# A change to a kernel

A Trainium2 kernel in raw Bass. Each change is traced through the code before it is run; then its result is given, and at the end why.

## The inputs

From the reference program:

~~~python
D_MODEL = 1024
BATCH = 1
SEQ = 1024
DEPTH = 1
GRID_W = 64
CTX_LEN = 256
EPS = 1e-6
ROPE_THETA = 10000.0
Q_BLOCK = 128
BRANCH_WIDTH = D_MODEL // 2
N_BRANCH = 3
DA_HEADS = 4
DA_V_DIM = BRANCH_WIDTH // DA_HEADS
DA_QK_DIM = DA_V_DIM // 2
POOL_WINDOWS = (2, 4, 8, 16)
POOL_GROUPS = 4
POOL_GROUP = BRANCH_WIDTH // POOL_GROUPS
WA_HEAD_DIM = 64
WA_HEADS = BRANCH_WIDTH // WA_HEAD_DIM
WA_KV_HEADS = 2
WA_GROUP = WA_HEADS // WA_KV_HEADS
WA_WINDOW = 128
WA_BLOCK = 128
D_FF = ((8 * D_MODEL + 3 * 256 - 1) // (3 * 256)) * 256
IN_SPLITS = (
    DA_HEADS * 2 * DA_QK_DIM,
    DA_HEADS * 2 * DA_QK_DIM,
    DA_HEADS * DA_V_DIM,
    BRANCH_WIDTH,
    WA_HEADS * WA_HEAD_DIM,
    WA_KV_HEADS * WA_HEAD_DIM,
    WA_KV_HEADS * WA_HEAD_DIM,
    N_BRANCH * D_MODEL,
)
kernel_name = 'hybrid_diffattn_pool_swa_adaln_block'
_drawn_inputs = setup_inputs
def setup_inputs(seed: int = 0) -> dict:
    key = jax.random.key(seed)
    ks = jax.random.split(key, 17)
    def nrm(k, shape, s):
        return jax.random.normal(k, shape, jnp.float32) * s
    return {
        'x': nrm(ks[0], (BATCH, SEQ, D_MODEL), 1.0),
        'c': nrm(ks[1], (BATCH, D_MODEL), 1.0),
        'ctx': nrm(ks[2], (BATCH, CTX_LEN, D_MODEL), 1.0),
        'c_ctx': nrm(ks[3], (D_MODEL,), 1.0),
        'w_ada': nrm(ks[4], (DEPTH, D_MODEL, 6 * D_MODEL), 0.5 * D_MODEL ** -0.5),
        'b_ada': nrm(ks[5], (DEPTH, 6 * D_MODEL), 0.02),
        'norm_g': 1.0 + nrm(ks[6], (DEPTH, 4, D_MODEL), 0.02),
        'w_in': nrm(ks[7], (DEPTH, D_MODEL, IN_WIDTH), D_MODEL ** -0.5),
        'da_lambda': nrm(ks[8], (DEPTH, 4, DA_QK_DIM), 0.1),
        'da_subln_g': 1.0 + nrm(ks[9], (DEPTH, DA_V_DIM), 0.02),
        'pool_w': nrm(ks[10], (DEPTH, POOL_GROUPS, POOL_GROUP, POOL_GROUP), POOL_GROUP ** -0.5),
        'pool_scale': 1.0 + nrm(ks[11], (DEPTH, BRANCH_WIDTH), 0.02),
        'wa_sink': nrm(ks[12], (DEPTH, WA_HEADS), 0.5),
        'w_branch': nrm(ks[13], (DEPTH, N_BRANCH, BRANCH_WIDTH, D_MODEL), BRANCH_WIDTH ** -0.5),
        'w_out': nrm(ks[14], (DEPTH, D_MODEL, D_MODEL), D_MODEL ** -0.5),
        'w_ffn_in': nrm(ks[15], (DEPTH, D_MODEL, 2 * D_FF), D_MODEL ** -0.5),
        'w_ffn_out': nrm(ks[16], (DEPTH, D_FF, D_MODEL), D_FF ** -0.5),
    }
def setup_inputs(seed=0):
    import zlib
    import numpy as np
    out = dict(_drawn_inputs(seed))
    spreads = {}
    factors = {'norm_g': 4.145, 'da_lambda': 5.024, 'da_subln_g': 8.0, 'pool_scale': 8.0, 'wa_sink': 8.0}
    for name, (base, spread) in spreads.items():
        noise = np.random.default_rng([zlib.crc32(name.encode()), seed]).standard_normal(out[name].shape)
        drawn = base * np.exp(spread * noise) if base else spread * noise
        out[name] = jnp.asarray(drawn.astype(out[name].dtype))
    for name, factor in factors.items():
        out[name] = (out[name] * factor).astype(out[name].dtype)
    return out
~~~

## The kernel

This version passes the check below. Parts that the changes do not touch are left out, as marked.

~~~python
import math
from contextlib import ExitStack
import numpy as np
import concourse.bass as bass
from concourse import mybir
F32 = mybir.dt.float32
F32R = mybir.dt.float32r
BF16 = mybir.dt.bfloat16
ALU = mybir.AluOpType
ACT = mybir.ActivationFunctionType
AX = mybir.AxisListType
P = 128
D = 1024
SEQ = 1024
CTX = 256
TOK = SEQ + CTX
KC = D // P
TL = SEQ // P
TT = TOK // P
HALF = 512
# ... lines 21 to 24 left out
HD = 64
# ... lines 26 to 40 left out
KH = KC // 2
def parts_product(pe, out, stat, mov, first, last, onto=False):
    (sh, sl), (mh, ml) = stat, mov
    pe.matmul(out, sh, mh, start=first, stop=False, skip_group_check=onto)
    pe.matmul(out, sh, ml, start=False, stop=False, skip_group_check=onto)
    return pe.matmul(out, sl, mh, start=False, stop=last, skip_group_check=onto)
class Chain:
    def __init__(self, eng, sem, base=0):
        self.eng, self.sem, self.base, self.n = eng, sem, base, 0
    def did(self, ins):
        ins.then_inc(self.sem, 1)
        self.n += 1
    def settle(self):
        self.eng.wait_ge(self.sem, self.base + self.n)
    def link(self, ins):
        self.did(ins)
        self.settle()
def wide_product(pe, outs, stat, movs, first, last):
    sh, sl = stat
    for out, (mh, ml) in zip(outs, movs):
        pe.matmul(out, sh, mh, start=first, stop=False)
        pe.matmul(out, sh, ml, start=False, stop=False)
    for out, (mh, ml) in zip(outs, movs):
        mm = pe.matmul(out, sl, mh, start=False, stop=last)
# ... lines 65 to 70 left out
def mixer_in(nc, sem, banks, io, keep):
    h_hi, h_lo, ident, neg_lam, sub_g = (keep[n] for n in ("h_hi", "h_lo", "ident", "neg_lam", "sub_g"))
# ... lines 73 to 78 left out
    PAIRS = "ggrgrururgrgr" + "g" * 7
    NP = len(PAIRS)
    order = {kind: [p for p in range(NP) if PAIRS[p] == kind] for kind in "gru"}
    before = lambda kinds, p: sum(PAIRS[i] in kinds for i in range(p))
    assert [len(order[k]) for k in "gru"] == [12, 6, 2]
    with ExitStack() as ctx:
# ... lines 85 to 88 left out
        xt = [over(4096 * c, f"xt{c}", [P, 4, D]) for c in range(2)]
        xt.append(xt[0])
        ada = [piece(room, 4096 + 1024 * j) for j in range(4)] + [over(4096 + 1024 * j, f"ada{j}", [P, KC, P])[:] for j in range(4)]
        k_set = lambda j, at: (over(at, f"kw_hi{j}", [P, KC, P], F32R), over(at + 1024, f"kw_lo{j}", [P, KC, P], F32R),
# ... lines 93 to 95 left out
        v_hi, v_lo = (over(5120 * j, n, [P, KC, 2 * VW], F32R) for j, n in enumerate(("v_hi", "v_lo")))
# ... lines 97 to 99 left out
        kw_hi, kw_lo, kw_raw = zip(*k_sets)
# ... lines 101 to 123 left out
        xr = [room[:, 2048 + 1024 * j:3072 + 1024 * j] for j in range(2)]
        x_hi = [room[:, 4096 + 1024 * j:5120 + 1024 * j].bitcast(F32R) for j in range(2)]
        cos, sin = room[:, 6144:7168], room[:, 7168:8192]
        SWAP = [d ^ 1 for d in range(32)]
        LATE = [14, 15, 16, 17]
        late_w = [piece(room, at) for at in (0, 1024, 6144, 7168)]
        late_acc = room[:, 2048:4096]
        late_in, late_used, late_out = [sem(f"pr_late{j}") for j in range(4)], sem("pr_late_used"), sem("pr_late_out")
        cond, econd, silu = sb("cond", [P, 2, KC]), sb("econd", [P, 2, KC]), sb("silu", [P, KC, 2])
        ada_b, norm_g = sb("ada_b", [P, 48]), sb("norm_g", [P, 4, KC])
# ... lines 134 to 136 left out
        rows = spare[0:2, 512:1024].rearrange("p (a n) -> p a n", a=2)
        row_bank = lambda k: banks[(6, 7, 2, 3)[k % 4]]
# ... lines 139 to 144 stand in the diff
        turned, full_ready, hi_ready, dve = sem("in_turned"), sem("in_full"), sem("in_hi"), sem("in_dve")
        lo_ready = [sem(f"in_lo{j}") for j in range(2)]
# ... lines 147 to 150 left out
        kh_ready, kl_ready, kc_done, kc_hi, kc_lo = (sem(f"in_{n}") for n in ("kh", "kl", "kc_done", "kc_hi", "kc_lo"))
        kc_out = [sem(f"in_kc_out{j}") for j in range(2)]
        kq_done, kq_copied = sem("in_kq_done"), sem("in_kq_copied")
        t1_sum, t3_sum, t2_sum, t4_sum = (sem(f"in_{n}_sum") for n in ("t1", "t3", "t2", "t4"))
# ... lines 155 to 158 left out
        c11, c12, c21, c22, sigmoids = sem("pr_c11"), sem("pr_c12"), sem("pr_c21"), sem("pr_c22"), sem("pr_sig")
        ost_out, rope_out = [sem(f"pr_ost_out{j}") for j in range(2)], [sem(f"pr_rope_out{j}") for j in range(2)]
# ... lines 161 to 167 stand in the diff
                return [(0, 0)]
            if p and PAIRS[p - 1] == "r":
# ... lines 170 to 172 left out
        def parted(p):
            return tiles_of(p)[:1] + (tiles_of(p - 1)[1:] if p else [])
        def place(rt):
            if rt == 0:
                return 12
            n, j = divmod(rt - 1, 2)
            return n + 4 * j if n < 4 else 8 + 2 * (n - 4) + j
# ... lines 180 to 196 stand in the diff
            sp.dma_start(xt[1][:], xv[:, 4:8, :]).then_inc(x_in[1], 16)
            sp.wait_ge(turned, 8)
            sp.dma_start(xt[2][:, 0:2, :], cv).then_inc(x_in[2], 16)
# ... lines 200 to 203 left out
            def load_k(j):
                src = io["w_kw"] if j == 4 else io["w_pairs"][j, 1]
                sp.dma_start(kw_raw[j][:], src).then_inc(kw_in[j], 16)
# ... lines 207 to 222 left out
                store_v(t)
            sp.wait_ge(v_done, TT)
# ... lines 225 to 235 stand in the diff
            sp.wait_ge(kq_done, 2)
            load_raw(1)
            def store_rope(rt, s):
                sp.wait_ge(rx_lo, rt + 1)
                sp.dma_start(io["qk"][place(rt), 0, :, 0:SEQ], x_hi[s].bitcast(F32)).then_inc(rope_out[s], 16)
                sp.dma_start(io["qk"][place(rt), 1, :, 0:SEQ], xr[s]).then_inc(rope_out[s], 16)
            for p in range(NP):
                if p + 2 < NP:
                    sp.wait_ge(w_lo_ready, PRODUCTS * (p + 1))
                    load_raw(p + 2)
                for rt, s in sorted(parted(p)):
                    store_rope(rt, s)
                if p in LATE:
                    first = 4 * LATE.index(p)
                    if first:
                        sp.wait_ge(late_used, first)
                    else:
                        sp.wait_ge(rx_ready, 1 + 2 * len(order["r"]))
                    for j in range(4):
                        sp.dma_start(late_w[j], io["w_ada"][3 * KC + first + j]).then_inc(late_in[j], 16)
                if p == LATE[-1] + 1:
                    sp.wait_ge(late_used, 2 * KC)
                    sp.dma_start(io["late"], late_acc).then_inc(late_out, 16)
                    sp.wait_ge(late_out, 16)
                    for j in range(2):
# ... lines 261 to 264 left out
                if PAIRS[p] != "r":
                    dst = io["gates"].rearrange("i m p n -> (i m) p n") if PAIRS[p] == "g" else io["u"]
                    first = 2 * before(PAIRS[p], p)
# ... lines 268 to 270 left out
                    sp.wait_ge(c12, p + 1)
                    sp.dma_start(dst[first], ost[:, 0:2, :].rearrange("p a n -> p (a n)")).then_inc(ost_out[0], 16)
# ... lines 273 to 275 left out
                    sp.wait_ge(c21, p + 1)
                    sp.dma_start(dst[first + 1], ost[:, 2:4, :].rearrange("p a n -> p (a n)")).then_inc(ost_out[1], 16)
            for j in range(2):
                sp.wait_ge(ost_out[j], 16 * before("gu", NP))
        @block.tensor
        def _(pe):
            def transposes(u):
                c, k = UN[u]
                pe.wait_ge(xn_ready, CH[c][-1] + 1)
                if u >= 2:
                    pe.wait_ge(full_ready, u - 1)
                for j in range(len(CH[c])):
                    mm = pe.transpose(banks[4 + u % 2][:, j * P:(j + 1) * P], xt[c][:, j, k * P:(k + 1) * P], ident[:])
                mm.then_inc(turned, 1)
            def turn_rows(k):
                pe.wait_ge(row_ready, k + 1)
# ... lines 292 to 302 stand in the diff
                                       start=(kk == 0), stop=(kk == KC - 1))
# ... lines 304 to 310 stand in the diff
                if t >= 2:
                    pe.wait_ge(v_copied, 2 * (t - 1))
                tok = slice(t * P, (t + 1) * P)
                for k in range(KC):
# ... lines 315 to 325 left out
                    if k in SPREAD.get(t, {}):
                        transposes(SPREAD[t][k])
            for j in range(5):
# ... lines 329 to 331 left out
                if j == 4:
                    pe.wait_ge(kc_lo, 1)
                for k in range(KC):
                    mm = parts_product(pe, banks[4 + j % 4][:, 0:CTX], (kw_hi[j][:, k, :], kw_lo[j][:, k, :]),
# ... lines 336 to 345 stand in the diff
            ONTO = (3, 5, 6)
            for p in range(NP):
                for i in range(PRODUCTS):
# ... lines 349 to 351 left out
                    if p == 1 and i == 0:
                        pe.wait_ge(kc_lo, 5)
                        pe.wait_ge(kq_copied, 2)
                    if p >= 2 and i in (0, 1, 2, 4):
                        pe.wait_ge({0: c11, 1: c12, 2: c21, 4: u2_ready}[i], p - 1)
# ... lines 357 to 359 left out
                    for k in range(KH):
                        if p == 0 and i in (1, 2, 4, 6):
                            pe.wait_ge(cut_lo[{1: "T1", 2: "T3", 4: "T2", 6: "T4"}[i]], k + 1)
                        mm = parts_product(pe, out, (w_hi[i][:, k, :], w_lo[i][:, k, :]), at_k(MOVING[i], k),
# ... lines 364 to 368 left out
        SUMS = {1: 2, 2: 1, 4: 3, 5: 4}
        @block.scalar
# ... lines 371 to 378 stand in the diff
                act.wait_ge(mean_ready, c + 1)
                act.activation(rs[:, a:b], ss[:, a:b], ACT.Sqrt).then_inc(rs_ready, 1)
            def modulate(u):
# ... lines 382 to 390 left out
                dst = ctx_full[k % 4] if c == 2 else hf[c][:, k, :]
                act.activation(dst, banks[4 + u % 2][:, 0:w], ACT.Identity, scale=A[:, k, i:i + 1],
                               bias=shift[:, k, i:i + 1]).then_inc(full_ready, 1)
            def values(t):
# ... lines 395 to 397 left out
                for n in range(2):
                    act.activation(v_st[t % 2][:, n * VW:(n + 1) * VW], banks[2 * (t % 2) + n][:, 0:VW], ACT.Copy).then_inc(v_copied, 1)
            def k_weight_hi(j):
                act.wait_ge(kw_in[j], 16)
                act.activation(kw_hi[j][:], kw_raw[j][:], ACT.Copy).then_inc(kh_ready, 1)
            def moving_hi(name, b, src, k):
                act.activation(at_k(b, k)[0] if b is not T4 else b[0][k],
                               src[:, k, :] if b is not T4 else src[:, k, :].rearrange("p (a n) -> p a n", a=2),
                               ACT.Copy).then_inc(cut_hi[name], 1)
            def k_context(j):
                act.wait_ge(kc_done, j + 1)
                if j == 0:
                    for s in range(2):
                        act.wait_ge(v_out[s], 16 * TT // 2)
                if j >= 2:
                    act.wait_ge(kc_out[j % 2], 16 * (j // 2))
                act.activation(kc_st[j % 2][:, 0, :].bitcast(F32R), banks[4 + j % 4][:, 0:CTX], ACT.Copy).then_inc(kc_hi, 1)
# ... lines 415 to 422 stand in the diff
            statistics(0)
            for u in range(0, 8):
                modulate(u)
            for k in range(KC):
                if k % 2 == 0:
                    act.wait_ge(wv_in[k // 2], 16)
                act.activation(v_hi[:, k, :], v_raw[:, k, :], ACT.Copy).then_inc(vh_ready, 1)
# ... lines 430 to 455 left out
            def weight_hi(p, i):
# ... lines 457 to 464 left out
                act.activation(w_hi[i], source(p, i), ACT.Copy).then_inc(w_hi_ready, 1)
            k_context(0)
            k_weight_hi(4)
            k_context(1)
            act.wait_ge(kc_done, 2)
# ... lines 470 to 485 stand in the diff
            for k in range(KH):
# ... lines 487 to 495 left out
            def first_product(p):
# ... lines 497 to 502 left out
                act.activation(t1, banks[4 * (p % 2)], ACT.Copy).then_inc(t1_ready, 1)
            def second_product(p):
# ... lines 505 to 507 left out
                act.activation(z[:], banks[4 * (p % 2) + 2], ACT.Copy).then_inc(p5_ready, 1)
            def upper_left(p):
                act.wait_ge(acc_done, p * PRODUCTS + 4)
                if PAIRS[p] == "r":
                    act.wait_ge(rope_out[0], 32 * (before("r", p) + 1))
                    act.activation(xr[0][:, 0:HALF], banks[4 * (p % 2)], ACT.Copy).then_inc(c11, 1)
                else:
                    act.wait_ge(ost_out[0], 16 * before("gu", p))
                    act.activation(ost[:, 0, :], banks[4 * (p % 2)], ACT.Sigmoid if PAIRS[p] == "g" else ACT.Copy).then_inc(c11, 1)
            def gate(p, done, part):
                if PAIRS[p] == "g":
                    act.wait_ge(done, p + 1)
                    act.activation(ost[:, part, :], ost[:, part, :], ACT.Sigmoid).then_inc(sigmoids, 1)
            def rope_hi(rt, s):
                act.wait_ge(rx_ready, rt + 1)
                if rt == 0:
                    act.wait_ge(cut_lo["T3"], KH)
                act.activation(x_hi[s], xr[s], ACT.Copy).then_inc(rx_hi, 1)
# ... lines 526 to 531 stand in the diff
                second_product(p)
                for rt, j in parted(p):
                    if j:
                        rope_hi(rt, j)
# ... lines 536 to 541 left out
                    weight_hi(p + 1, 3)
                    weight_hi(p + 1, 4)
# ... lines 544 to 553 stand in the diff
            src = ctx_full[k % 4] if c == 2 else hf[c][:, k, :]
            eng.wait_ge(hi_ready, u + 1)
            eng.tensor_tensor(h_lo[:, k, t0:t0 + w], src, h_hi[:, k, t0:t0 + w].bitcast(F32), ALU.subtract)\
               .then_inc(lo_ready[u % 2], 1)
        def moving_lo(eng, name, b, src, k):
            eng.wait_ge(cut_hi[name], k + 1)
            part = src[:, k, :].rearrange("p (a n) -> p a n", a=2) if b is T4 else src[:, k, :]
            eng.tensor_tensor(at_k(b, k)[1], part, at_k(b, k)[0].bitcast(F32), ALU.subtract).then_inc(cut_lo[name], 1)
        @block.gpsimd
        def _(pool):
# ... lines 564 to 566 left out
            def rope_cos(rt, s):
                if rt == 0:
                    pool.wait_ge(kq_copied, 2)
                    pool.wait_ge(table_in, 32)
                    pool.wait_ge(cut_lo["T2"], KH)
                else:
                    p = order["r"][(rt - 1) // 2]
                    pool.wait_ge(c21 if s else c11, p + 1)
                    pool.wait_ge(c22 if s else c12, p + 1)
                    pool.wait_ge(rx_ready, rt)
                pool.tensor_tensor(rot, xr[s], cos, ALU.mult).then_inc(rot_ready, 1)
# ... lines 578 to 584 left out
            pool.tensor_tensor(T3f, B22f, T3f, ALU.subtract).then_inc(t3_sum, 1)
# ... lines 586 to 593 left out
            for p in range(NP):
                more, roped = p + 1 < NP, tiles_of(p)
# ... lines 596 to 603 left out
        def _(v):
            ch = Chain(v, dve)
            def copy_rows(k):
                v.wait_ge(ada_used, 2 * k + 2)
                if k >= 2:
                    v.wait_ge(row_turned, k - 1)
                v.tensor_copy(rows[:, k % 2, :], row_bank(k)[0:2, 0:2 * P]).then_inc(row_ready, 1)
            def modulation(k):
                v.wait_ge(row_turned, k + 1)
                ps = row_bank(k)[:, 2 * P:2 * P + 4]
                v.tensor_scalar(shift[:, k, :], ps[:, 0:2], ada_b[:, k:k + 1], None, ALU.add).then_inc(ab_ready, 1)
                v.tensor_scalar(A[:, k, :], ps[:, 2:4], scale_b[:, k:k + 1], norm_g[:, 0, k:k + 1], ALU.add, ALU.mult)\
                 .then_inc(ab_ready, 1)
            def statistics(c):
                a, b = CH[c][0], CH[c][-1] + 1
                v.wait_ge(sq_done, b)
                v.tensor_scalar(ss[:, a:b], ss[:, a:b], 1.0 / D, EPS, ALU.mult, ALU.add).then_inc(mean_ready, 1)
                v.wait_ge(rs_ready, c + 1)
                ch.link(v.reciprocal(rs[:, a:b], rs[:, a:b]))
                for t in CH[c]:
                    v.tensor_scalar(xt[c][:, t - a, :], xt[c][:, t - a, :], rs[:, t:t + 1], None, ALU.mult).then_inc(xn_ready, 1)
            def unit(u):
                c, k = UN[u]
                w, t0 = len(CH[c]) * P, CH[c][0] * P
                src = ctx_full[k % 4] if c == 2 else hf[c][:, k, :]
                v.wait_ge(full_ready, u + 1)
                v.tensor_copy(h_hi[:, k, t0:t0 + w], src).then_inc(hi_ready, 1)
                if u % 2 == 0:
                    low_part(v, u)
            def k_weight_lo(j):
                v.wait_ge(kh_ready, j + 1)
                v.tensor_tensor(kw_lo[j][:], kw_raw[j][:], kw_hi[j][:].bitcast(F32), ALU.subtract).then_inc(kl_ready, 1)
            def k_context(j):
# ... lines 637 to 648 stand in the diff
                                             scale=1.0, scalar=0.0, op0=ALU.mult, op1=ALU.add,
                                             accum_out=lamd[:, i:i + 1])
            ins.then_inc(lam_dots, 1)
            v.wait_ge(lam_exp, 1)
# ... lines 653 to 665 stand in the diff
            statistics(1)
            for u in range(8, 16):
                unit(u)
# ... lines 669 to 671 left out
            for u in range(16, len(UN)):
                unit(u)
            def s13(p):
                left, right = raw[p % 2]
                v.wait_ge(raw_in[p % 2], 32 * (p // 2 + 1))
                if p:
                    v.wait_ge(w_lo_ready, p * PRODUCTS - 4)
                v.tensor_tensor(s3[:], left[:, 0:KH], right[:, 0:KH], ALU.subtract).then_inc(s_ready, 1)
                v.wait_ge(s_ready, p * 4 + 1)
                v.tensor_tensor(right[:, 0:KH], right[:, 0:KH], right[:, KH:KC], ALU.add).then_inc(s_ready, 1)
# ... lines 682 to 693 left out
            k_context(0)
            k_weight_lo(4)
# ... lines 696 to 711 stand in the diff
            for k in range(KH):
                moving_lo(v, "T2", T2, T1f, k)
# ... lines 714 to 717 left out
            def shared(p):
                v.wait_ge(acc_done, p * PRODUCTS + 5)
                v.wait_ge(t1_ready, p + 1)
                for done in (c22, c12, c21):
# ... lines 722 to 724 left out
            def target(p, row, half):
                if PAIRS[p] == "r":
                    v.wait_ge(rope_out[row], 32 * (before("r", p) + 1 - row))
                    return xr[row][:, half * HALF:(half + 1) * HALF]
# ... lines 729 to 737 left out
            def upper_right(p):
                v.wait_ge(acc_done, p * PRODUCTS + 6)
                v.tensor_tensor(target(p, 0, 1), u2, banks[4 * (p % 2) + 2], ALU.add).then_inc(c12, 1)
            def lower_left(p):
                v.wait_ge(acc_done, p * PRODUCTS + 7)
                v.tensor_tensor(target(p, 1, 0), u2, banks[4 * (p % 2) + 3], ALU.add).then_inc(c21, 1)
            def rope_swap(rt, s):
                if rt == 0:
                    v.wait_ge(kq_copied, 2)
                    v.wait_ge(table_in, 32)
                    v.wait_ge(cut_lo["T2"], KH)
                else:
                    p = order["r"][(rt - 1) // 2]
                    v.wait_ge(c21 if s else c11, p + 1)
                    v.wait_ge(c22 if s else c12, p + 1)
                    v.wait_ge(rx_ready, rt)
                ch.did(v.stream_shuffle(sw, xr[s], SWAP))
            def rope_sin():
                ch.settle()
                ch.did(v.tensor_tensor(sw, sw, sin, ALU.mult))
            def rope_sum(rt, s):
                ch.settle()
                v.wait_ge(rot_ready, rt + 1)
                v.tensor_tensor(xr[s], rot, sw, ALU.add).then_inc(rx_ready, 1)
# ... lines 762 to 794 stand in the diff
                        rope_lo(rt, j)
                if roped:
                    rope_sin()
                if more:
# ... lines 799 to 804 stand in the diff
                lower_right(p)
                if more:
                    s4(p + 1)
                if roped:
# ... lines 809 to 820 stand in the diff
    split = lambda tile, part: io["qk"][tile, part].rearrange("(s d) n -> d s n", d=HD)
    for part, a in ((0, 0), (1, HD)):
# ... lines 823 to 829 left out
def load_window_qk(io, sp, kv, buffers, landed):
    qs, k_st, k_sw = buffers
    k = io["qk"][12]
    for dst, a, part in ((k_st, 0, 0), (k_st, HD, 1), (k_sw, 0, 1), (k_sw, HD, 0)):
        for d0, s0, w in ((0, SEQ, CTX), (CTX, 0, SEQ)):
            sp.dma_start(dst[a:a + HD, d0:d0 + w].bitcast(F32), k[part, kv * HD:(kv + 1) * HD, s0:s0 + w]).then_inc(landed, 16)
    for n in range(2):
        for part, a in ((0, 0), (1, HD)):
            src = io["qk"][8 + 2 * kv + n, part].rearrange("(s d) n -> d s n", d=HD)
            sp.dma_start(qs[n][a:a + HD, :, 0:SEQ].bitcast(F32), src[:, :, 0:SEQ]).then_inc(landed, 16)
def diff(nc, sem, banks, io, keep):
    psum, ident, neg_lam, o, ss = keep["psum"], keep["ident"], keep["neg_lam"], keep["o"], keep["o_ss"]
# ... lines 842 to 844 left out
    with ExitStack() as ctx:
# ... lines 846 to 860 left out
        WW = SEQ + 2 * PAD
        G, PIECES, RING_P = len(POOL_WINDOWS), 2 * KC, 3
        upad, inv = sb("upad", [P, WW]), sb("inv", [P, SEQ])
        win = [sb(f"win{j}", [P, WW]) for j in range(2)]
        late_w = [sb(f"late_w{j}", [P, KC, P]) for j in range(RING_P)]
# ... lines 866 to 877 left out
        def slot(it, i, what):
            n = 3 * (i - LAG_TURN) + RING.index(what)
# ... lines 880 to 882 left out
        def _(sp):
            def load_piece(n):
                if n >= RING_P:
                    sp.wait_ge(piece_used, n - RING_P + 1)
                sp.dma_start(late_w[n % RING_P][:], io["w_ada"][2 * KC + n if n < KC else 4 * KC + n]).then_inc(piece_in[n % RING_P], 16)
# ... lines 888 to 910 left out
        def _(pool):
            ch = Chain(pool, pool_step)
            ch.did(pool.memset(upad[:, 0:PAD], 0.0))
            ch.link(pool.memset(upad[:, PAD + SEQ:], 0.0))
            for g, w in enumerate(POOL_WINDOWS):
                pool.wait_ge(u_in, 32 * (g + 1))
                src, width, step, i = upad, WW, 1, 0
                while step < w:
                    dst = win[i]
                    ch.link(pool.tensor_tensor(dst[:, 0:width - step], src[:, 0:width - step], src[:, step:width], ALU.add))
                    src, width, step, i = dst, width - step, 2 * step, 1 - i
# ... lines 922 to 927 left out
            silu_x = keep["silu_x"]
# ... lines 929 to 989 left out
        def _(act):
# ... lines 991 to 997 left out
            def copy_out(it, i, what):
# ... lines 999 to 1001 left out
                act.activation(at[t % 2][:, tiles[0]:tiles[-1] + 1, :],
                               banks[6 + b].rearrange("p (k n) -> p k n", n=P), ACT.Copy).then_inc(free[b], 1)
            def copy_last(it, i):
# ... lines 1005 to 1007 left out
                if t >= 1:
                    act.activation(o[:, bass.ds(it * TILES + (t - 1), 1), :].rearrange("p a n -> p (a n)"),
                                   banks[6 + b][:, 2 * P:3 * P], ACT.Copy, scale=rec[:, (t - 1) % 4, 0:1]).then_inc(o_ready, 1)
# ... lines 1011 to 1040 left out
        def _(v):
            def maximum(ch, it, i, s):
                v.wait_ge(sc_done[s], it * TILES + i + 1)
                ch.link(v.tensor_reduce(mx[:, s:s + 1], psum[:, 3 * s * HALF:3 * s * HALF + TOK], AX.X, ALU.max))
                v.tensor_scalar(neg_m[:, i % 2, s:s + 1], mx[:, s:s + 1], -SCALE, None, ALU.mult).then_inc(neg_ready[s], 1)
# ... lines 1046 to 1051 left out
            def combine(it, t):
# ... lines 1053 to 1055 left out
                v.scalar_tensor_tensor(out=a[t % 2][:], in0=e[t % 2][1][:], scalar=c1[:, t % 2:t % 2 + 1],
                                       in1=e[t % 2][0][:], op0=ALU.mult, op1=ALU.add).then_inc(a_ready, 1)
# ... lines 1058 to 1072 left out
def window(nc, sem, banks, io, keep):
    psum, ident, y_hi, y_lo = keep["psum"], keep["ident"], keep["y_hi"], keep["y_lo"]
# ... lines 1075 to 1081 left out
    with ExitStack() as ctx:
# ... lines 1083 to 1139 left out
        def _(sp):
# ... lines 1141 to 1144 left out
            for i in range(2):
                sp.dma_start(row_in_sb[2 * i], io["b_ada"][0:1, (2 + 3 * i) * D:(3 + 3 * i) * D].to_broadcast([P, D])).then_inc(rows_in, 16)
                sp.dma_start(row_in_sb[2 * i + 1], io["norm_g"][1 + 2 * i:2 + 2 * i, :].to_broadcast([P, D])).then_inc(rows_in, 16)
# ... lines 1148 to 1247 left out
        def _(act):
# ... lines 1249 to 1266 left out
            def output_hi(kv, u):
                b, used = slot(kv, "out", u)
                act.wait_ge(turned[b], used + 1)
                dst = y_hi[2][:, bass.ds(kv * 2 + u % 2, 1), u // 2 * P:(u // 2 + 1) * P].rearrange("p a q -> p (a q)")
# ... lines 1271 to 1336 left out
        def _(v):
# ... lines 1338 to 1362 left out
            def copy_out(kv, u, part):
                b, used = slot(kv, "turn", u, part)
                v.wait_ge(turned[b], used + 1)
                for n0, s, k0, cnt in split_runs(squares(u)[part]):
                    ins = v.tensor_copy(pt[u % 2][:, s, k0:k0 + cnt, :],
# ... lines 1368 to 1422 left out
def merge(nc, sem, banks, io, keep):
# ... lines 1424 to 1426 left out
    with ExitStack() as ctx:
# ... lines 1428 to 1435 left out
        small_in, one_ready, sums_done = sem("mg_small_in"), sem("mg_one"), sem("mg_sums")
# ... lines 1437 to 1493 left out
        def _(v):
# ... lines 1495 to 1508 left out
            with v.Fori(0, TURNS // 2) as it:
                ch = Chain(v, dve, it * OWN + SETUP)
                for q in range(4):
# ... lines 1512 to 1514 left out
                    for i in range(3):
                        r = (3 * q + i) % 4
                        v.wait_ge(acc_done, t * 3 + i + 8)
                        ins = v.tensor_tensor(out if i == 0 else tmp[:], psum[:, 2 * r * HALF:2 * (r + 1) * HALF],
# ... lines 1519 to 1527 left out
def residual(nc, sem, banks, io, keep):
    psum, ident, m, h2, b1_hi, b1_lo = (keep[n] for n in ("psum", "ident", "m", "h2", "b1_hi", "b1_lo"))
# ... lines 1530 to 1532 left out
    with ExitStack() as ctx:
# ... lines 1534 to 1542 left out
        x_in, x_out = ([sem(f"rs_{n}{j}") for j in range(2)] for n in ("x_in", "x_out"))
# ... lines 1544 to 1697 left out
def ffn_in(nc, sem, banks, io, keep):
    psum, h2 = keep["psum"], keep["h2"]
    PRODUCTS = 7
    with ExitStack() as ctx:
# ... lines 1702 to 1715 left out
        src = {T1: h2[:, 0:KH, 0:HALF], T3: h2[:, 0:KH, HALF:SEQ], T2: h2[:, 0:KH, 0:HALF], B22: h2[:, KH:KC, HALF:SEQ],
# ... lines 1717 to 1795 left out
        def source(q, i):
            gate, up = raw[q % 2]
# ... lines 1798 to 1906 left out
        def _(v):
            def s13(p, q):
                gate, up = raw[q % 2]
                v.wait_ge(w_in[q % 2], (p - q % 2) * 16 + 32)
                if q:
                    v.wait_ge(w_lo_ready, p * PRODUCTS - 4)
                v.tensor_tensor(s3[:], gate[:, 0:KH], up[:, 0:KH], ALU.subtract).then_inc(s_ready, 1)
                v.wait_ge(s_ready, p * 4 + 1)
                v.tensor_tensor(up[:, 0:KH], up[:, 0:KH], up[:, KH:KC], ALU.add).then_inc(s_ready, 1)
            def s2(p, q):
                gate, up = raw[q % 2]
# ... lines 1918 to 1920 left out
            def s4(p, q):
                gate, up = raw[q % 2]
# ... lines 1923 to 1992 left out
def ffn_out(nc, sem, banks, io, keep):
    psum, f_raw, f_in, w_raw, w_in = keep["psum"], keep["f_raw"], keep["f_in"], keep["stage"], keep["u_in"]
    T = 4
# ... lines 1996 to 1998 left out
    with ExitStack() as ctx:
# ... lines 2000 to 2007 left out
        x_in, row_in = [sem(f"fo_x_in{t}") for t in range(T)], sem("fo_row_in")
# ... lines 2009 to 2151 left out
def tables():
# ... lines 2153 to 2159 left out
    cos, sin = np.cos(ang).astype(f), np.sin(ang).astype(f)
# ... lines 2161 to 2171 left out
def lay_out(x, c, ctx, c_ctx, w_ada, b_ada, norm_g, w_in, da_lambda, da_subln_g, pool_w, pool_scale, wa_sink,
# ... lines 2173 to 2186 left out
    cT = a(np.stack([np.asarray(c)[0], np.asarray(c_ctx)]).reshape(2, KC, P).transpose(2, 0, 1))
# ... lines 2188 to 2198 left out
def program(nc, io, upto=99):
    with ExitStack() as ctx:
        lasting = lambda name: ctx.enter_context(nc.semaphore(name))
        taken = []
        def sem(name):
            taken.append(nc.alloc_semaphore(name=name))
            return taken[-1]
        tensor = lambda stack, n, s, d=F32, side="left": stack.enter_context(nc.sbuf_tensor(n, s, d, side=side))
        psum = ctx.enter_context(nc.psum_tensor("psum", [P, 8 * HALF], F32))
        banks = [psum[:, i * HALF:(i + 1) * HALF] for i in range(8)]
# ... lines 2209 to 2278 left out
    io = {k: nc.dram_tensor(f"in_{k}", a.shape, mybir.dt.from_np(a.dtype), kind="ExternalInput").ap()
          for k, a in laid.items()}
    for k, shape in SCRATCH.items():
        io[k] = nc.dram_tensor(f"{k}_dram", shape, F32, kind="Internal").ap()
# ... lines 2283 to 2286 left out
~~~

## The check

Each version is built for the chip and then run in the instruction-level simulator with its race detector on. The run must end, and the outputs must be finite and agree with the reference within bounds. A version can fail by a data race, a semaphore race, a deadlock, NaN or inf, wrong values, a read of memory that it has not written, or a refusal by the build. The simulator fills memory that was never written with NaN and refuses most reads of bytes that still belong to an earlier tile. The race detector takes semaphore waits and drains, with what follows from them, as order. Queue order serves between TensorE's matmuls and transposes, except in the row-tile case below; on another engine it does not order a compute instruction's write after an earlier compute instruction's read, whatever the distance. It also counts as data races, when nothing orders them, two engines on one PSUM bank and 32-partition quadrant, reads included; two matmuls from different row tiles of one tiling mode into one bank and quadrant; and two Pool instructions in which different Q7 cores both read or both write the same 16 partitions, the cores being counted from each operand's start partition. A wait on an engine's compute instruction covers its earlier compute instructions. Most reads of SBUF or PSUM bytes last written under another tensor's name are refused, padding included.

## Change 1, to the kernel above

~~~diff
--- before.py
+++ after.py
@@ -139,6 +139,8 @@
         row_ready, row_turned = sem("in_rows"), sem("in_rows_turned")
         ss, rs = sb("ss", [P, TT]), sb("rs", [P, TT])
         small_in, x_in = sem("in_small"), [sem(f"in_x{c}") for c in range(3)]
+        cond_in = sem("in_cond")
+        x0_in = [sem(f"in_x0_{t}") for t in range(4)]
         ada_in, wv_in = [sem(f"in_ada{j}") for j in range(ADA_BUFS)], [sem(f"in_wv{j}") for j in range(4)]
         e_ready, silu_ready, ada_used, ab_ready = sem("in_e"), sem("in_silu"), sem("in_ada_used"), sem("in_ab")
         sq_done, mean_ready, rs_ready, xn_ready = sem("in_sq"), sem("in_mean"), sem("in_rs"), sem("in_xn")
@@ -161,7 +163,7 @@
         table_in, rot_ready, rx_ready, rx_hi, rx_lo = (sem(f"pr_{n}") for n in ("table", "rot", "rx", "rx_hi", "rx_lo"))
         def moved(c, k):
             return c * KC + k
-        SPREAD = {2: {6: 8, 7: 9}, 3: {0: 10, 1: 11, 3: 12, 4: 13, 5: 14, 6: 15},
+        SPREAD = {0: {0: 6, 2: 7}, 2: {6: 8, 7: 9}, 3: {0: 10, 1: 11, 3: 12, 4: 13, 5: 14, 6: 15},
                   5: {3: 16, 7: 17}, 6: {1: 18, 4: 19, 7: 20}, 7: {1: 21, 4: 22, 7: 23}}
         def tiles_of(p):
             if p == 1:
@@ -180,17 +182,20 @@
         block = ctx.enter_context(nc.Block())
         @block.sync
         def _(sp):
-            for dst, src in ((cond[:], io["cT"]), (ada_b[:], io["b_adaT"]), (norm_g[:], io["norm_gT"]), (ident[:], io["ident"]),
+            sp.dma_start(cond[:], io["cT"]).then_inc(cond_in, 16)
+            for dst, src in ((ada_b[:], io["b_adaT"]), (norm_g[:], io["norm_gT"]), (ident[:], io["ident"]),
                              (sub_g[:], io["sub_g"])):
                 sp.dma_start(dst, src).then_inc(small_in, 16)
             sp.dma_start(spare[:, 0:4 * HD], io["da_lambda"].to_broadcast([P, 4 * HD])).then_inc(small_in, 16)
             xv = io["x"].rearrange("(t p) d -> p t d", p=P)
             cv = io["ctx"].rearrange("(t p) d -> p t d", p=P)
-            sp.dma_start(xt[0][:], xv[:, 0:4, :]).then_inc(x_in[0], 16)
             for i in range(ADA):
                 if i >= ADA_BUFS:
                     sp.wait_ge(ada_used, i - ADA_BUFS + 1)
                 sp.dma_start(ada[i % ADA_BUFS], io["w_ada"][i // 2 + KC * (i % 2)]).then_inc(ada_in[i % ADA_BUFS], 16)
+                if i in (1, 3, 5, 7):
+                    t = i // 2
+                    sp.dma_start(xt[0][:, t, :], xv[:, t, :]).then_inc(x0_in[t], 16)
             for j in range(4):
                 sp.dma_start(v_raw[:, 2 * j:2 * j + 2, :], io["w_v"][:, 2 * j:2 * j + 2, :]).then_inc(wv_in[j], 16)
             sp.wait_ge(ada_used, ADA)
@@ -225,11 +230,12 @@
             load_k(4)
             load_raw(0)
             store_v(9)
-            sp.wait_ge(t2_sum, 1)
-            sp.wait_ge(t3_sum, 1)
-            sp.dma_start(cos, io["cos"]).then_inc(table_in, 16)
-            sp.dma_start(sin, io["sin"]).then_inc(table_in, 16)
             for j in range(5):
+                if j == 3:
+                    sp.wait_ge(t2_sum, 1)
+                    sp.wait_ge(t3_sum, 1)
+                    sp.dma_start(cos, io["cos"]).then_inc(table_in, 16)
+                    sp.dma_start(sin, io["sin"]).then_inc(table_in, 16)
                 sp.wait_ge(kc_lo, j + 1)
                 sp.dma_start(io["qk"][4 + j if j < 4 else 12, :, :, SEQ:TOK].rearrange("a p n -> p a n"), kc_st[j % 2])\
                   .then_inc(kc_out[j % 2], 16)
@@ -292,11 +298,15 @@
                 for j in range(2):
                     mm = pe.transpose(row_bank(k)[:, 2 * P + 2 * j:2 * P + 2 * j + 2], rows[:, k % 2, j * P:(j + 1) * P], ident[0:2, 0:2])
                 mm.then_inc(row_turned, 1)
+            BETWEEN = {12: 1, 13: 2, 14: 3, 15: 4}
+            pe.wait_ge(small_in, 80)
             pe.wait_ge(silu_ready, 1)
             for k in range(KC):
                 if k >= 4:
                     pe.wait_ge(ab_ready, 2 * (k - 3))
                 for i in (2 * k, 2 * k + 1):
+                    if i in BETWEEN:
+                        transposes(BETWEEN[i])
                     pe.wait_ge(ada_in[i % ADA_BUFS], 16 * (i // ADA_BUFS + 1))
                     for kk in range(KC):
                         mm = pe.matmul(row_bank(k)[0:2, (i % 2) * P:(i % 2 + 1) * P], silu[:, kk, :], ada[i % ADA_BUFS][:, kk, :],
@@ -304,7 +314,9 @@
                     mm.then_inc(ada_used, 1)
                 if k:
                     turn_rows(k - 1)
-                transposes(k)
+                if k == 5:
+                    transposes(0)
+            transposes(5)
             turn_rows(KC - 1)
             for t in range(TT):
                 c = t // 4
@@ -336,10 +348,10 @@
                                        (h_hi[:, k, SEQ:TOK], h_lo[:, k, SEQ:TOK]), k == 0, k == KC - 1)
                 mm.then_inc(kc_done, 1)
             for n in (1, 0):
-                pe.wait_ge(kc_lo, 4 - n)
+                pe.wait_ge(kc_lo, 3 - n)
                 tok = slice(n * HALF, (n + 1) * HALF)
                 for k in range(KC):
-                    mm = parts_product(pe, banks[7 - n], (kw_hi[4][:, k, :], kw_lo[4][:, k, :]),
+                    mm = parts_product(pe, banks[6 - n], (kw_hi[4][:, k, :], kw_lo[4][:, k, :]),
                                        (h_hi[:, k, tok], h_lo[:, k, tok]), k == 0, k == KC - 1)
                 mm.then_inc(kq_done, 1)
             BANK = (0, 2, 3, 0, 1, 2, 3)
@@ -371,8 +383,11 @@
         def _(act):
             def statistics(c):
                 a, b = CH[c][0], CH[c][-1] + 1
-                act.wait_ge(x_in[c], 16)
+                if c:
+                    act.wait_ge(x_in[c], 16)
                 for t in CH[c]:
+                    if c == 0:
+                        act.wait_ge(x0_in[t], 16)
                     if t:
                         act.wait_ge(sq_done, t)
                     act.activation(junk, xt[c][:, t - a, :], ACT.Square, accum_out=ss[:, t:t + 1]).then_inc(sq_done, 1)
@@ -415,8 +430,8 @@
             def k_window(n):
                 act.wait_ge(kq_done, 2 - n)
                 act.wait_ge(cut_lo["T4"], KH)
-                act.activation(xr[0][:, n * HALF:(n + 1) * HALF], banks[7 - n], ACT.Copy).then_inc(kq_copied, 1)
-            act.wait_ge(small_in, 96)
+                act.activation(xr[0][:, n * HALF:(n + 1) * HALF], banks[6 - n], ACT.Copy).then_inc(kq_copied, 1)
+            act.wait_ge(cond_in, 16)
             act.activation(econd[:], cond[:], ACT.Exp, scale=-1.0).then_inc(e_ready, 1)
             act.wait_ge(lam_dots, 1)
             act.activation(lamd[:, 2:4], lamd[:, 0:2], ACT.Exp).then_inc(lam_exp, 1)
@@ -470,16 +485,16 @@
             act.wait_ge(t1_sum, 1)
             for k in range(KH):
                 moving_hi("T1", T1, T1f, k)
+            k_context(2)
             weight_hi(0, 0)
-            k_context(2)
+            k_context(3)
+            k_context(4)
             weight_hi(0, 1)
-            k_context(3)
             weight_hi(0, 2)
             act.wait_ge(kc_done, 4)
             act.wait_ge(t3_sum, 1)
             for k in range(KH):
                 moving_hi("T3", T3, T3f, k)
-            k_context(4)
             weight_hi(0, 3)
             act.wait_ge(kc_done, 5)
             act.wait_ge(t4_sum, 1)
@@ -526,6 +541,8 @@
             for p in range(NP):
                 more, roped = p + 1 < NP, tiles_of(p)
                 first_product(p)
+                if p:
+                    gate(p - 1, c21, 2)
                 if more:
                     weight_hi(p + 1, 0)
                     weight_hi(p + 1, 1)
@@ -544,10 +561,10 @@
                 gate(p, c22, 3)
                 if more:
                     weight_hi(p + 1, 5)
-                gate(p, c12, 1)
                 if more:
                     weight_hi(p + 1, 6)
-                gate(p, c21, 2)
+                gate(p, c12, 1)
+            gate(NP - 1, c21, 2)
         def low_part(eng, u):
             c, k = UN[u]
             w, t0 = len(CH[c]) * P, CH[c][0] * P
@@ -637,12 +654,12 @@
                 v.wait_ge(kc_hi, j + 1)
                 v.tensor_tensor(kc_st[j % 2][:, 1, :].bitcast(F32R), banks[4 + j % 4][:, 0:CTX], kc_st[j % 2][:, 0, :], ALU.subtract)\
                  .then_inc(kc_lo, 1)
-            v.wait_ge(small_in, 96)
             v.wait_ge(e_ready, 1)
             ch.link(v.tensor_scalar(econd[:], econd[:], 1.0, None, ALU.add))
             ch.link(v.reciprocal(econd[:], econd[:]))
             v.tensor_tensor(silu[:].rearrange("p k c -> p c k"), cond[:], econd[:], ALU.mult).then_inc(silu_ready, 1)
             ch.did(v.tensor_tensor(keep["silu_x"][:], cond[:, 0, :], econd[:, 0, :], ALU.mult))
+            v.wait_ge(small_in, 80)
             ch.did(v.tensor_scalar(scale_b, ada_b[:, KC:2 * KC], 1.0, None, ALU.add))
             for i in range(2):
                 ins = v.tensor_tensor_reduce(out=lamp[:, i, :], in0=lamv[:, 2 * i, :], in1=lamv[:, 2 * i + 1, :],
@@ -653,13 +670,27 @@
             ch.did(v.scalar_tensor_tensor(out=neg_lam[:], in0=lamd[:, 3:4], scalar=-LAM_INIT, in1=lamd[:, 2:3],
                                           op0=ALU.add, op1=ALU.subtract))
             ch.link(v.tensor_scalar(sub_g[:], sub_g[:], 1.0 - LAM_INIT, None, ALU.mult))
+            copy_rows(0)
+            for k in range(3):
+                copy_rows(k + 1)
+                modulation(k)
             statistics(0)
-            copy_rows(0)
-            for k in range(KC):
-                if k + 1 < KC:
-                    copy_rows(k + 1)
-                modulation(k)
-                unit(k)
+            copy_rows(4)
+            modulation(3)
+            copy_rows(5)
+            modulation(4)
+            unit(0)
+            unit(1)
+            copy_rows(6)
+            modulation(5)
+            unit(2)
+            copy_rows(7)
+            modulation(6)
+            unit(3)
+            unit(4)
+            modulation(7)
+            for u in range(5, 8):
+                unit(u)
             for k in range(KC):
                 v.wait_ge(vh_ready, k + 1)
                 v.tensor_tensor(v_lo[:, k, :], v_raw[:, k, :], v_hi[:, k, :].bitcast(F32), ALU.subtract).then_inc(vl_ready, 1)
@@ -696,16 +727,16 @@
             k_context(1)
             for k in range(KH):
                 moving_lo(v, "T1", T1, T1f, k)
+            k_context(2)
             v.wait_ge(cut_lo["T1"], KH)
             v.wait_ge(t3_sum, 1)
             v.tensor_tensor(T1f, B22f, T1f, ALU.subtract).then_inc(t2_sum, 1)
+            k_context(3)
+            k_context(4)
             v.wait_ge(t2_sum, 1)
+            s13(0)
             v.tensor_tensor(T4f, T4f, T1f, ALU.subtract).then_inc(t4_sum, 1)
-            k_context(2)
-            s13(0)
-            k_context(3)
             s2(0)
-            k_context(4)
             for k in range(KH):
                 moving_lo(v, "T4", T4, T4f, k)
             s4(0)
@@ -762,33 +793,32 @@
             def rope_lo(rt, s):
                 v.wait_ge(rx_hi, rt + 1)
                 v.tensor_tensor(xr[s].bitcast(F32R), xr[s], x_hi[s].bitcast(F32), ALU.subtract).then_inc(rx_lo, 1)
-            def late_sums(first):
+            def late_sum(p, j):
+                if p not in LATE:
+                    return
                 silu_x = keep["silu_x"]
-                if first == 0:
+                n = 4 * LATE.index(p) + j
+                out = late_acc[:, n * P:(n + 1) * P]
+                if n == 0:
                     v.wait_ge(rope_out[0], 32 * 7)
-                if first == 8:
+                if n == 8:
                     v.wait_ge(rope_out[1], 32 * 6)
-                for j in (0, 2):
-                    outs = [late_acc[:, (first + j + a) * P:(first + j + a + 1) * P] for a in range(2)]
-                    for k in range(KC):
-                        for a, out in enumerate(outs):
-                            if k == 0:
-                                v.wait_ge(late_in[j + a], 16 * (first // 4 + 1))
-                                ins = v.tensor_scalar(out, late_w[j + a][:, 0, :], silu_x[:, 0:1], None, ALU.mult)
-                            else:
-                                v.wait_ge(dve, ch.n - (a == 0 or k < KC - 1))
-                                ins = v.scalar_tensor_tensor(out=out, in0=late_w[j + a][:, k, :], scalar=silu_x[:, k:k + 1], in1=out,
-                                                             op0=ALU.mult, op1=ALU.add)
-                            if k < KC - 1:
-                                ch.did(ins)
-                            else:
-                                ins.then_inc(late_used, 1)
+                v.wait_ge(late_in[j], 16 * (n // 4 + 1))
+                ch.link(v.tensor_scalar(out, late_w[j][:, 0, :], silu_x[:, 0:1], None, ALU.mult))
+                for k in range(1, KC):
+                    ins = v.scalar_tensor_tensor(out=out, in0=late_w[j][:, k, :], scalar=silu_x[:, k:k + 1], in1=out,
+                                                 op0=ALU.mult, op1=ALU.add)
+                    if k < KC - 1:
+                        ch.link(ins)
+                    else:
+                        ins.then_inc(late_used, 1)
             for p in range(NP):
                 more, roped = p + 1 < NP, tiles_of(p)
                 if more:
                     s13(p + 1)
                 if roped:
                     rope_swap(*roped[0])
+                late_sum(p, 0)
                 read_early(p)
                 for rt, j in parted(p):
                     if j:
@@ -799,6 +829,7 @@
                     s2(p + 1)
                 if roped:
                     rope_sum(*roped[0])
+                late_sum(p, 1)
                 shared(p)
                 if len(roped) > 1:
                     rope_swap(*roped[1])
@@ -809,12 +840,12 @@
                     rope_lo(*roped[0])
                 if len(roped) > 1:
                     rope_sin()
+                late_sum(p, 2)
                 upper_right(p)
                 if len(roped) > 1:
                     rope_sum(*roped[1])
                 lower_left(p)
-                if p in LATE:
-                    late_sums(4 * LATE.index(p))
+                late_sum(p, 3)
 HEAD_DMAS = 7
 def load_head(io, sp, h, buffers, landed):
     q, k, ks, val = buffers
~~~

### Trace

1. The hunks in order.
- New semaphores `cond_in` and `x0_in[0..3]`.
- `SPREAD` gains `0: {0: 6, 2: 7}`, so two transposes move into the value product.
- SP: `cond` gets its own semaphore and `small_in` has five DMAs. `xt[0]` arrives as four tiles after ada pieces 1, 3, 5, 7. The cos/sin loads move before j == 3.
- PE: waits for `small_in` 80; `transposes` 0 follows k == 5, 1 to 4 precede pieces 12 to 15, 5 follows the loop. The window K product uses banks 5 and 6 with `kc_lo` 2 and 3.
- ACT: per-tile x waits, `banks[6 - n]`, earlier `k_context`, moved sigmoid gates.
- DVE: rows/modulation/unit are reordered, as are `k_context` and the T sums. `late_sums(first)` becomes `late_sum(p, j)` at four points of a pair.

2. Is 80 right for `small_in`? `ada_b`, `norm_g`, `ident`, `sub_g` and `da_lambda` are five DMAs of 16, so 80 is the full total. `econd` and `silu` read only `cond`. ACT's Exp waits `cond_in` 16, DVE waits `e_ready`, and the order carries over. `ident` on PE is covered by `pe.wait_ge(small_in, 80)`.

3. x tiles: `xt[0][:, t, :]` loads have one semaphore each. waits `x0_in[t]` before the square of each tile t, and DVE's `statistics(0)` waits `sq_done` 4. No count is shared by two in-flight loads.

4. Do the transposes run in unit order? The queue gives 0 (after k = 5), 1, 2 (k = 6), 3, 4 (k = 7), 5, then 6 and 7 in t = 0, then 8 onward at t = 2. `turned` rises in order. Bank `4 + u % 2` is guarded by `full_ready, u - 1`. Row banks 6, 7, 2, 3 do not touch 4 and 5.

5. Does the row phase advance? DVE takes rows 0 to 3 with modulations 0 to 2, needing `ada_used` 8 and `row_turned` 3, both before any transpose on PE. `statistics(0)` then gives `xn_ready` 4. `copy_rows(4)` needs `ada_used` 10, and `modulation(3)` needs the turn after k = 4. `copy_rows(5)` needs 12, given before `turn_rows(4)`. `transposes(0)` comes next. `unit(0)` and `unit(1)` need transposes 0 and 1. Before piece 14, `transposes(3)` needs `full_ready` 2; before piece 15, `transposes(4)` needs 3. ACT can give both with modulations 0 to 2. `transposes(5)` needs `full_ready` 4, and `modulate(3)` has `turned` 4 and modulation 3. This phase finishes.

6. What must happen before `transposes(6)`? It stands at the end of the k = 0 body of t = 0: `for k in range(KC):` ... `if k in SPREAD.get(t, {}): transposes(...)`. The body between (315 to 325) is left out; by its place it is the value product. That product takes `v_hi[:, 0, :]` and `v_lo[:, 0, :]`, whose producers are printed. On ACT: `for u in range(0, 8): modulate(u)`, and only then `act.activation(v_hi[:, k, :], ...).then_inc(vh_ready, 1)`. On DVE, `v_lo` follows `for u in range(5, 8): unit(u)`.

7. Do these orders close a loop? PE's product k = 0 needs `v_hi` 0, which is behind `modulate(6)` and `modulate(7)` in ACT's queue. `modulate(6)` reads bank 4 after unit 6 is transposed, so it needs `turned` 7 (its wait is in the left-out 382 to 390). `turned` 7 comes from `transposes(6)`, behind product k = 0. The cycle is PE product 0 → ACT `v_hi` 0 → `modulate(6)` → PE `transposes(6)` → PE product 0. DVE has its own: `v_lo` 0 is behind `unit(6)`, which waits `full_ready` 7. The previous order issued `transposes(0..7)` before t = 0, so the loop is new. The waits at either end are unprinted, but without them the product would read unwritten weights, or ACT a bank that does not hold unit 6 yet.

8. Window K banks: n = 1 uses bank 5 after `kc_lo` 2 (context 1 was in bank 5); n = 0 uses bank 6 after 3 (context 2 in bank 6). Contexts 3 and 4 are in 7 and 4. ACT copies `banks[6 - n]` and n matches `kq_done, 2 - n`. `pe.wait_ge(kc_lo, 5)` and `kq_copied` 2 still precede pair 1. Nothing wrong here.

9. Context on ACT: `k_context(3)` needs `kc_out[1]` 16 and `k_context(4)` needs `kc_out[0]` 32. SP at j == 3 first waits `t2_sum` and `t3_sum`, after storing j = 0, 1, 2. `k_context(4)` needs only the j = 2 store, already issued. DVE gives `t2_sum` before `k_context(3)`. `s13(0)` between is disjoint from T4f as printed. No loop appears here.

10. `late_sum(14, 0)`: who loads `late_w[0]`? `LATE[0]` = 14. SP's p = 14 body first runs `for rt, s in sorted(parted(p)): store_rope(rt, s)`, and only afterwards issues the `late_in[j]` DMAs. `PAIRS[12]` is "r" (r at 2, 4, 6, 8, 10, 12), so `tiles_of(13)` has two tiles, rt 11 and 12. `parted(14)` holds `tiles_of(13)[1:]`, tile (12, 1). `store_rope(12, 1)` waits `rx_lo` ≥ 13.

11. When does DVE give the 13th `rx_lo`? In its p = 14 body: `late_sum(p, 0)`, `read_early(p)`, then `for rt, j in parted(p): if j: rope_lo(rt, j)`. The new call comes first and waits `late_in[0]` ≥ 16. SP cannot issue that DMA until `rx_lo` 13, and DVE cannot reach `rope_lo(12, 1)` until the DMA has landed. This is a second cycle, resting on printed lines apart from the body of `tiles_of`. The old code called `late_sums` after `lower_left(p)`, past `rope_lo`.

12. Gates: `gate(p - 1, c21, 2)` moves into the next pair after `first_product`. SP's ost waits are partly left out (268 to 270, 273 to 275). `c21` p comes from the previous DVE body, and no cycle shows in the printed lines. `late_sum`'s chain links each step before the last, so its accumulation is ordered.

13. Weighing: step 7 is met first, in the value phase, and holds on every schedule since it comes from queue order. Step 11 would stop the kernel at pair 14 even if step 7 did not. Both are circular waits and nothing earlier looks faulty, so the forecast is that the run hangs.

Verdict before the run: it deadlocks (chance of passing: 3 in 100).

### Result

The version deadlocked.

~~~text
DeadlockException: Deadlock detected!
simulate(): machine quiescent with 22 timeline(s) still parked — deadlock:
  core 0 I-3413: parked on SemWait { wait: SyncWait { sync_type: semaphore, id: 139, ant_name: Some("in_turned"), wait_mode: sem_ge_imm, wait_value: Some(7), wait_reg: None }, receive_overhead_ns: 4 }
  core 0 I-4245: parked on SemWait { wait: SyncWait { sync_type: semaphore, id: 141, ant_name: Some("in_hi"), wait_mode: sem_ge_imm, wait_value: Some(8), wait_reg: None }, receive_overhead_ns: 35 }
  core 0 I-4699: parked on SemWait { wait: SyncWait { sync_type: semaphore, id: 140, ant_name: Some("in_full"), wait_mode: sem_ge_imm, wait_value: Some(7), wait_reg: None }, receive_overhead_ns: 7 }
[cut]
~~~

## Trying a fix

Step 7 names the parked cycle: `in_turned` 7 is likely ACT's `modulate(6)`, `in_full` 7 DVE's `unit(6)`, `in_hi` 8 likely the low part of unit 7; the list is cut. Transposes 6 and 7 must precede the value product. Step 11's cycle needs `late_sum(p, 0)` after `rope_lo`.

~~~diff
--- before.py
+++ after.py
@@ -164,5 +164,5 @@
         def moved(c, k):
             return c * KC + k
-        SPREAD = {0: {0: 6, 2: 7}, 2: {6: 8, 7: 9}, 3: {0: 10, 1: 11, 3: 12, 4: 13, 5: 14, 6: 15},
+        SPREAD = {2: {6: 8, 7: 9}, 3: {0: 10, 1: 11, 3: 12, 4: 13, 5: 14, 6: 15},
                   5: {3: 16, 7: 17}, 6: {1: 18, 4: 19, 7: 20}, 7: {1: 21, 4: 22, 7: 23}}
         def tiles_of(p):
@@ -319,4 +319,6 @@
             transposes(5)
             turn_rows(KC - 1)
+            transposes(6)
+            transposes(7)
             for t in range(TT):
                 c = t // 4
@@ -819,9 +821,9 @@
                 if roped:
                     rope_swap(*roped[0])
-                late_sum(p, 0)
                 read_early(p)
                 for rt, j in parted(p):
                     if j:
                         rope_lo(rt, j)
+                late_sum(p, 0)
                 if roped:
                     rope_sin()
~~~

`transposes(6)` and `transposes(7)` need `full_ready` 5 and 6, hence likely modulations 4 and 5, which need no value product. All eight units can then finish before `v_hi` and `v_lo`. In pair 14 the 13th `rx_lo` now precedes the wait on `late_in[0]`, so SP can load. Counts and memory stay as they are. The risk left is a race or wait in left-out lines, above all around the moved gates; passing is more likely than not. Chance of passing: 80 in 100.

The patched version passed the check.

The run confirms that the patched version finishes and agrees with the reference; it was not run on a chip. The patch cures the fault. It gives up the overlap of transposes 6 and 7 with the value product, and `late_sum(p, 0)` now comes after `read_early` and the pair's `rope_lo`. That move guards against step 11's cycle, but no run tested it alone, so its need is not proven.

## Why change 1 failed

The rule comes from the code: each engine's wait stands ahead of the increment that the other needs, on queues that run in order. Before the change `transposes(k)` ran for all eight units before the value loop, and `late_sums` ran after `lower_left(p)`, past `rope_lo`. The waits are real semaphores on in-order queues, so a chip would hang too; not run.

The trace in hindsight. The forecast of a hang was right. Steps 6 and 7 decided it, and they hold. They rest on left-out lines for the product's body and for the waits in `modulate`; the message shows a parked wait for `in_turned` 7, as step 7 expects of `modulate(6)`. The parked wait for `in_full` 7 fits `unit(6)`, which comes after `unit(5)` has passed 6. So the `full_ready` 5 that `transposes(6)` needs was met, and TensorE must have stopped ahead of it. The wait of the product itself is in neither the printed lines nor the shown part of the message. Step 9's "disjoint from T4f as printed" rests on allocations that are left out. Steps 10 and 11 named a second cycle that the failing run stopped short of reaching; they take `tiles_of` partly from left-out lines.

To carry over. When work moves into a later loop of one engine's queue, list what that loop needs from the other engines before it reaches the moved work, and check whether their queues put the moved work's consumers ahead of producing it. Do the same for a wait moved earlier in a body whose later lines release the DMA it awaits.
